# A change to a kernel

A Trainium2 kernel in raw Bass. Each change is traced through the code before it is run; then its result is given, and at the end why.

## The inputs

From the reference program:

~~~python
D_MODEL = 1024
BATCH = 1
SEQ = 256
DEPTH = 1
HEAD_DIM = 64
N_FOX_HEADS = 8
N_DSA_HEADS = 8
N_IDX_HEADS = 4
IDX_DIM = 64
TOPK_MAX = 256
Q_BLOCK = 128
N_BUCKETS = 32
MAX_DISTANCE = 128
D_FF = 4 * D_MODEL
EPS = 1e-6
FOX_W = N_FOX_HEADS * HEAD_DIM
DSA_W = N_DSA_HEADS * HEAD_DIM
SPLIT_SIZES = [
    FOX_W, FOX_W, FOX_W,
    N_FOX_HEADS,
    DSA_W, DSA_W, DSA_W,
    N_IDX_HEADS * IDX_DIM,
    IDX_DIM,
    N_IDX_HEADS,
    D_MODEL, D_MODEL,
]
D_IN = int(sum(SPLIT_SIZES))
SPLIT_POINTS = [int(v) for v in np.cumsum(SPLIT_SIZES)[:-1]]
DEPTH_2 = 2
N_MIXERS = 3
D_FF_2 = 2816
LN_EPS = 1e-5
DEEPNORM_ALPHA = (2 * DEPTH_2) ** 0.25
DEEPNORM_BETA = (8 * DEPTH_2) ** -0.25
A_HEADS = 8
A_HEAD_DIM = D_MODEL // A_HEADS
MOBA_BLOCK = 256
MOBA_TOPK = 3
MOBA_Q_CHUNK = 32
REL_BUCKETS = 32
REL_MAX_EXACT = REL_BUCKETS // 2
REL_MAX_DIST = 128
POOL_WINDOWS = (2, 4, 8, 16)
POOL_GROUP = D_MODEL // len(POOL_WINDOWS)
C_HEADS = 4
C_HEAD_DIM = D_MODEL // C_HEADS
def setup_inputs(seed=0):
    out = dict(first_inputs(seed))
    for name, value in second_inputs(seed + 1).items():
        if name != "x":
            out[name + "_2"] = value
    return out
def setup_inputs(seed=0):
    import zlib
    import numpy as np
    out = dict(_drawn_inputs(seed))
    spreads = {}
    factors = {'g_norm1': 4.212,
     'b_forget': 6.509,
     'g_norm2': 4.159,
     'g_final': 8.031,
     'rel_bias_2': 5.203}
    for name, (base, spread) in spreads.items():
        noise = np.random.default_rng([zlib.crc32(name.encode()), seed]).standard_normal(out[name].shape)
        drawn = base * np.exp(spread * noise) if base else spread * noise
        out[name] = __import__('jax').numpy.asarray(drawn.astype(out[name].dtype))
    for name, factor in factors.items():
        out[name] = (out[name] * factor).astype(out[name].dtype)
    return out
~~~

## The kernel

This version passes the check below. Parts that the changes do not touch are left out, as marked.

~~~python
from contextlib import ExitStack
import numpy as np
import concourse.bass as bass
from concourse import mybir
P = 128
TOK = 2
D = 1024
KT = D // P
HALF = 512
F32 = mybir.dt.float32
F32R = mybir.dt.float32r
ALU = mybir.AluOpType
# ... lines 13 to 16 left out
NF = 8
DH = 64
# ... lines 19 to 41 left out
REV = 384
# ... lines 43 to 59 left out
    for part in range(2):
# ... lines 61 to 102 left out
BLOCKS = block_order()
MM_NO = {blk: i + 1 for i, blk in enumerate(BLOCKS)}
# ... lines 105 to 144 left out
TURN = {k: i for i, k in enumerate(k for k in ORDER if not by_feature(k))}
# ... lines 146 to 163 left out
def turn_banks_before():
    last, out = [None, None], {}
    for k in ORDER:
# ... lines 167 to 169 left out
        elif FEATURE_NO[k] % 2:
            out[k] = tuple(last)
            last = [k, k]
    return out
TURNED_BEFORE = turn_banks_before()
def feature_kts(key):
# ... lines 176 to 184 stand in the diff
def build(nc, t, out):
    with ExitStack() as ctx:
        def sb(name, shape, dt=F32):
            return ctx.enter_context(nc.sbuf_tensor(name, shape, dt))
        def bank(name):
            return ctx.enter_context(nc.psum_tensor(name, [P, HALF], F32))
        def sem(name):
            return ctx.enter_context(nc.semaphore(name))
        RAW = sb("RAW", [P, 2, 2048])
        WH = sb("WH", [P, 2, 4096], F32R)
        WL = sb("WL", [P, 2, 4096], F32R)
        AHL = sb("AHL", [P, KT, 512], F32R)
        AH, AL = AHL[:, :, 0:256], AHL[:, :, 256:512]
        hid_at = (nc.sbuf_base + 31) // 32 * 32
        HH = sb("HH", [P, 16, 256], F32R)
        HL = sb("HL", [P, 16, 256], F32R)
        X = sb("X", [P, TOK, D])
        Z = sb("Z", [P, TOK, D])
        ROWS = sb("ROWS", [P, 2, D])
        TAB = sb("TAB", [P, 8, TABW])
        ADA = sb("ADA", [P, 4, D])
# ... lines 206 to 208 left out
        PR = sb("PR", [P, 2, REV])
# ... lines 210 to 214 left out
        IDENT = sb("IDENT", [P, P])
        TRI = sb("TRI", [P, P])
        FLIP = sb("FLIP", [P, P])
        ONES = sb("ONES", [P, P])
# ... lines 219 to 225 left out
        COLS = sb("COLS", [P, 32])
        CC = COLS[:, 24:32]
        SCALE = sb("SCALE", [P, KT])
        SHIFT = sb("SHIFT", [P, KT])
# ... lines 230 to 235 left out
        RS = sb("RS", [P, TOK])
        SUMS = sb("SUMS", [P, TOK, 2])
        SQ = sb("SQ", [P, TOK, 2])
        MEAN = sb("MEAN", [P, TOK, 2])
        NHALF = sb("NHALF", [P, 1])
        NM = sb("NM", [P, 2, 2])
        SM = sb("SM", [P, 2, 2])
        RC = sb("RC", [P, 2, 2])
# ... lines 244 to 250 stand in the diff
        SIG = over("SIG", [P, 4, TOK, HALF], 8192)
        QF, KF = (over(n, [P, NF, 256], 16384 + 8192 * i) for i, n in enumerate(("QF", "KF")))
        IDXS = over("IDXS", [P, REV], 8192)
        QM = over("QM", [P, MH, 256], 0)
        KM = over("KM", [P, MH, 256], 8192)
        VM = over("VM", [P, TOK, D], 16384)
        YM = over("YM", [P, TOK, D], 24576)
        UU = over("UU", [P, TOK, D], 8192)
        POOLM = over("POOLM", [P, 4, TOK, 256], 24576)
        QI = PT[:, :, :].rearrange("p a b -> p (a b)")[:, 0:512].rearrange("p (a b) -> p a b", a=2)
        KI = PT[:, 1, 128:384]
        REVROW = PR[0:8, 1, :]
        JUNK = [buf[:, :, :].rearrange("p a b -> p (a b)")[:, 0:HALF] for buf in (PT, PR)]
        ROWCOL = TMP[0:32, 0, 0:P]
        RAW1 = TAB[:, :, :].rearrange("p a b -> p (a b)")
        XT = PIECE[:, :, :].rearrange("p a b -> p (a b)").rearrange("p (k n) -> p k n", n=256)
        MOD = ROWS[:, :, :].rearrange("p a b -> p (a b)").rearrange("p (k n) -> p k n", n=256)
        VD = Z[:, :, 0:512]
        VF = Z[:, :, 512:1024]
        YA = ROWS
        REVD = nc.dram_tensor("rev_rows", [2, 8, REV], F32, kind="Internal").ap()
        UPP = ctx.enter_context(nc.psum_tensor("UPP", [P, TOK, HALF], F32))
        UP = [UPP[:, i, :] for i in range(TOK)]
        Y = [[bank(f"Y{i}{h}") for h in range(2)] for i in range(TOK)]
        TBB = ctx.enter_context(nc.psum_tensor("TBB", [P, 2, HALF], F32))
        TB = [TBB[:, i, :] for i in range(2)]
        SB = Y[0]
        PTB = Y[1][0]
# ... lines 279 to 286 stand in the diff
        wl_done = sem("wl_done")
        mm_done = sem("mm_done")
        w_taken = sem("w_taken")
        up_copied = sem("up_copied")
# ... lines 291 to 293 left out
        tr_done = sem("tr_done")
# ... lines 295 to 322 left out
        scale_done = sem("scale_done")
        mod_done = sem("mod_done")
        mod_high = sem("mod_high")
        mod_low = sem("mod_low")
        acc_done = sem("acc_done")
# ... lines 328 to 333 left out
        in_x = [sem("in_x0"), sem("in_x1")]
        in_c = sem("in_c")
        in_small = sem("in_small")
        in_rel = sem("in_rel")
# ... lines 338 to 349 stand in the diff
        in_tab = sem("in_tab")
        uu_done = sem("uu_done")
        in_pool = sem("in_pool")
        out_ready = sem("out_ready")
# ... lines 354 to 356 left out
        def taps(u, tile_end):
            _, _, width, kts = UNITS[u]
            quarter = width * kts // 4
            return quarter_no(u, (tile_end + quarter - 1) // quarter - 1)
# ... lines 361 to 364 left out
        for n, (u, tok) in enumerate(WIDES):
# ... lines 366 to 399 left out
        def slot_free(u, q):
# ... lines 401 to 403 left out
            return (mm_done, MM_NO[u - 2, 1]) if n == 4 else (w_taken, 3 * (u - 2) + n)
        last_bout = UNIT[("bout", 1)]
        def raw_half(u, half):
# ... lines 407 to 417 stand in the diff
                return bout_in[half], 32
            n = u + 1 - (u > last_bout)
            return raw_in[half], 32 * (n - (u > 1) - (u > 3))
# ... lines 421 to 432 left out
        def _(sp):
            gu, dn = t["ffn_w_gu_2"], t["ffn_w_down_2"]
            def src(name):
# ... lines 436 to 445 left out
                    "dn": lambda: (dn[i, j], 0), "moba": lambda: (t["a_w_in_2"][0], name[1] * HALF),
                    "aout": lambda: (t["a_w_out_2"][0], 0), "bin": lambda: (t["b_w_in_2"][0], 0),
                    "bout": lambda: (t["b_w_out_2"][0], 0),
# ... lines 449 to 466 stand in the diff
                dst = raw_half(u, half)[:, 0:n]
                if name[0] == "misc":
                    w = t["w_in"].rearrange("(k p) n -> p k n", p=P)[:, 4 * half:4 * half + 4, :]
                    d = dst.rearrange("p (k n) -> p k n", k=4)
                    return [(d[:, :, 0:N_I], w[:, :, OFF_I:OFF_I + N_I]),
                            (d[:, :, N_I:MISC], w[:, :, OFF_F:OFF_F + NF])]
                if name[0] == "grp":
                    w = t["b_w_group_2"][0]
                    return [(dst[:, 512 * g:512 * g + 512].rearrange("p (k n) -> p k n", k=2),
                             w[2 * half + g].rearrange("(k p) n -> p k n", p=P)) for g in range(2)]
                if name[0] == "gu":
                    m, c = src(name)
                    w = m.rearrange("(k p) n -> p k n", p=P)[:, 4 * half:4 * half + 4, :]
                    d = dst.rearrange("p (k g n) -> p k g n", k=4, g=2)
                    return [(d[:, :, g, :], w[:, :, g * DFF2 + c:g * DFF2 + c + GC]) for g in range(2)]
                if kind == "wide":
                    m, c = src(name)
                    w = m.rearrange("(k p) n -> p k n", p=P)
                    d = dst.rearrange("p (k n) -> p k n", k=4)
                    return [(d[:, 2 * g:2 * g + 2, :],
                             w[:, 4 * half + 2 * g:4 * half + 2 * g + 2, c:c + HALF]) for g in range(2)]
                m, _ = src(name)
                k0 = {("dn", 4): 14, ("dn", 5): 18}.get((name[0], name[-1]),
                                                        0 if name[0] == "br" else 4 * name[-1])
                k0 += (kts // 2) * half
                w = m.rearrange("(k p) n -> p k n", p=P)
                d = dst.rearrange("p (k n) -> p k n", n=D)
                if kts == 4:
                    return [(d[:, g, :], w[:, k0 + g, :]) for g in range(2)]
                return [(d[:, 0, 512 * g:512 * g + 512], w[:, k0, 512 * g:512 * g + 512]) for g in range(2)]
            def raw_load(u, half):
                for dd, ss in raw_parts(u, half):
# ... lines 499 to 512 stand in the diff
            for u in range(2, len(UNITS)):
                for half in range(2):
# ... lines 515 to 523 stand in the diff
                        before = {4: 2, last_bout + 1: last_bout - 1}.get(u, u - 1)
                        sp.wait_ge(wl_done, quarter_no(before, 2 * half + 1))
                    raw_load(u, half)
            for tok in range(TOK):
                for h in range(2):
                    s = slice(h * HALF, (h + 1) * HALF)
                    sp.wait_ge(out_ready, 2 * tok + h + 1)
                    sp.dma_start(out[0, tok * P:(tok + 1) * P, s], X[:, tok, s]).then_inc(out_done, 16)
            sp.wait_ge(out_done, 32 * TOK)
        @block.gpsimd
        def _(gp):
            seq = [0]
            def step(ins):
                seq[0] += 1
                ins.then_inc(g_seq, 1)
                gp.wait_ge(g_seq, seq[0])
            step(gp.memset(IDENT[:, :], 0.0))
# ... lines 541 to 557 left out
            def table_read(n):
                gp.wait_ge(rev_out, 16 * (n + 1))
                gp.wait_ge(w_taken, 4)
# ... lines 561 to 573 left out
            wada = t["w_ada"].rearrange("(k p) n -> p k n", p=P)
# ... lines 575 to 581 left out
            gp.wait_ge(mod_low, KT)
            pieces(0, 2)
            step(gp.memset(ADA[:, 0:2, :], 0.0))
            gp.dma_start(ADA[0:1, :, :], t["b_ada"][2 * D:6 * D].rearrange("(o a n) -> o a n", o=1, a=4)
# ... lines 586 to 591 left out
            gp.wait_ge(pad_done, 3)
            gp.memset(KF[64:65, :, :], 1.0).then_inc(pad_done, 1)
            pieces(2, 4)
            gp.wait_ge(pad_done, 4)
# ... lines 596 to 602 stand in the diff
            gp.wait_ge(tr_done, TURN[("y", 1, 0)] + 1)
            gp.dma_start(ROWS[:, 0, :], t["g_norm2"].partition_broadcast(P)).then_inc(in_rows, 16)
            gp.dma_start(ROWS[:, 1, :], t["g_final"].partition_broadcast(P)).then_inc(in_rows, 16)
            rsqrt(1, EPS)
            pieces(PIECES + 2, 32)
            rsqrt(2, EPS)
            def rows(before, layer, j):
                gp.wait_ge(tmp_v, TMP_V[(before, 1, 1)])
                gp.dma_start(ROWS[:, 0, :], t["ln_g_2"][layer, j].partition_broadcast(P)).then_inc(in_rows, 16)
                gp.dma_start(ROWS[:, 1, :], t["ln_b_2"][layer, j].partition_broadcast(P)).then_inc(in_rows, 16)
# ... lines 613 to 623 left out
            gp.dma_start(ADA[:, 0, :], t["b_scale_2"][0].partition_broadcast(P)).then_inc(in_pool, 16)
            rsqrt(6, LN_EPS / ALPHA ** 2)
            gp.wait_ge(mm_done, MM_NO[UNIT[("dn", 2, 5)], 1])
# ... lines 627 to 632 left out
        def _(pe):
# ... lines 634 to 637 left out
            def quarters(u, tok, end):
                if tok == 0:
                    pe.wait_ge(wl_done, taps(u, end))
            def quarter_taken(mm, u, tok, end):
                _, _, width, kts = UNITS[u]
                if tok == 1 and end < width * kts and end % (width * kts // 4) == 0:
                    mm.then_inc(w_taken, 1)
            def wide(u, tok, chain=None, turns=None, head=None):
# ... lines 646 to 649 left out
                for k in range(kts):
# ... lines 651 to 658 left out
                    mm = three(dst[:, 0:width], AH[:, k, ts], AL[:, k, ts], WH[:, u % 2, w], WL[:, u % 2, w],
                               k == 0, k == kts - 1)
                    quarter_taken(mm, u, tok, (k + 1) * width)
                mm.then_inc(mm_done, 1)
            def feature(u, part, inner=None):
# ... lines 664 to 669 left out
                for k, block in order:
                    if k == 0:
# ... lines 672 to 675 left out
                        else:
                            pe.wait_ge(*up_emptied[up_before[u, part][block]])
# ... lines 678 to 681 left out
                    mm = pe.matmul(banks[:, block, 256:512], WL[:, u % 2, w], AH[:, k, :], start=False,
# ... lines 683 to 685 left out
                mm.then_inc(mm_done, 1)
            def deep(u, tok, ah, al, k0, first, last, product, turns=None, banks=None, ks=None):
# ... lines 688 to 700 left out
                for k, h in steps:
# ... lines 702 to 706 left out
                    mm = three(dst[h][:, :], ah[:, k0 + k, ts], al[:, k0 + k, ts], WH[:, u % 2, w],
# ... lines 708 to 710 left out
                    elif (k, h) == (kts - 1, 0):
                        mm.then_inc(half_done, 1)
                if ks[-1] == kts - 1:
                    mm.then_inc(mm_done, 1)
# ... lines 715 to 719 left out
            def turn(key, blocks, source, order=IDENT):
# ... lines 721 to 725 left out
                for i in range(blocks):
                    mm = pe.transpose(dst[:, i * P:(i + 1) * P], source[:, i * P:(i + 1) * P], order[:, :])
                mm.then_inc(tr_done, 1)
# ... lines 729 to 754 left out
            def turn_probs(a):
# ... lines 756 to 758 left out
                for i in range(3):
                    mm = pe.transpose(PTB[:, i * P:(i + 1) * P], PR[:, a % 2, i * P:(i + 1) * P], IDENT[:, :])
                mm.then_inc(pt_tr, 1)
# ... lines 762 to 779 left out
            pe.transpose(bank_of(("col",))[:, 0:32], ROWCOL[:, :], IDENT[0:32, 0:32]).then_inc(tr_done, 1)
            pe.wait_ge(g_seq, CONSTANTS)
            pe.wait_ge(cmr_done, 1)
            def rev_row(n):
                dst = bank_of(("tab", n))
                pe.matmul(dst[0:8, 0:REV], REL[0:NB + 1, :], ONEHOT[:, :], start=True, stop=True
                          ).then_inc(tr_done, 1)
            def ada_sum(c, col):
                dst = bank_of(("ada", c))
                pe.matmul(dst[:, :], ONES[:, :], ADA[:, col // 2, (col % 2) * HALF:(col % 2 + 1) * HALF],
                          start=True, stop=True).then_inc(tr_done, 1)
# ... lines 791 to 822 stand in the diff
                               raw_half(u, k // 4)[:, o:o + width], start=k == 0, stop=k == KT - 1)
                quarter_taken(mm, u, tok, (k + 1) * width)
                if k == KT - 1:
                    mm.then_inc(mm_done, 1)
            def opening(u, toks, ks):
                width = UNITS[u][2]
                for k in ks:
                    for tok in toks:
                        if tok == 0:
                            pe.wait_ge(mod_low, k + 1)
                        quarters(u, tok, (k + 1) * width)
                        ts, w = slice(tok * P, (tok + 1) * P), slice(k * width, (k + 1) * width)
                        mm = three(up_bank(u, tok)[:, 0:width], AH[:, k, ts], AL[:, k, ts], WH[:, u, w], WL[:, u, w],
                                   k == 0, k == KT - 1)
                        quarter_taken(mm, u, tok, (k + 1) * width)
# ... lines 838 to 872 stand in the diff
            pe.wait_ge(lf_done, 2)
            pe.matmul(dst[0:NF, 0:P], LFS[:, 0, :], TRI[:, :], start=True, stop=True)
            pe.matmul(dst[0:NF, P:256], LFS[:, 1, :], TRI[:, :], start=True, stop=False)
            pe.matmul(dst[0:NF, P:256], LFS[:, 0, :], ONES[:, :], start=False, stop=True).then_inc(tr_done, 1)
            ready(("qi", 1))
            for h in range(NI):
                if h >= 2:
                    pe.wait_ge(tmp_s, TMP_S["qf", h - 2])
                r = slice(64 * (h % 2), 64 * (h % 2) + 64)
                pe.matmul(IDX[h][:, 0:P], QI[r, h // 2, 0:P], KI[r, 0:P], start=True, stop=True)
                mm = pe.matmul(IDX[h][:, P:REV], QI[r, h // 2, P:256], KI[r, 0:256], start=True, stop=True)
                mm.then_inc(idx_done, 1)
# ... lines 885 to 944 left out
            def up_phase(units, blocks, chain, buf, late):
                first = UNIT[units[0]]
                for u, tok in [blk for blk in WIDES if first <= blk[0] < first + len(units)]:
# ... lines 948 to 952 left out
                    opening = chain and u < first + 2
# ... lines 954 to 1030 left out
            def pooled(tok, half):
                dst = bank_of(("pool", tok, half))
                pe.wait_ge(uu_done, tok + 1)
                for i in range(4):
                    cb = 4 * half + i
                    ch = slice(cb * P, (cb + 1) * P)
                    mm = pe.matmul(dst[:, i * P:(i + 1) * P], UU[:, tok, ch], POOLM[:, cb // 2, tok, tok * P:(tok + 1) * P],
                                   start=True, stop=tok == 0)
                    if tok:
                        n = max(WINDOWS)
                        mm = pe.matmul(dst[:, i * P:i * P + n], UU[:, 0, ch], POOLM[:, cb // 2, 0, P:P + n],
                                       start=False, stop=True)
                mm.then_inc(tr_done, 1)
            def grouped(tok, half):
# ... lines 1045 to 1047 left out
                for g in (2 * half, 2 * half + 1):
                    for k in range(2):
# ... lines 1050 to 1052 left out
                        mm = three(Y[tok][g // 2][:, (g % 2) * 256:(g % 2 + 1) * 256], HH[:, 2 * g + k, ts],
                                   HL[:, 2 * g + k, ts], WH[:, u % 2, w], WL[:, u % 2, w], k == 0, k == 1)
                        quarter_taken(mm, u, tok, o + 256)
                if half:
                    mm.then_inc(mm_done, 1)
# ... lines 1058 to 1075 left out
            for tok in range(TOK):
                for g in range(2):
                    ready(("g", tok, g))
                    deep(UNIT[("bout", g)], tok, AH, AL, 4 * g, g == 0, g == 1, "bout",
                         {(0, 1): ("g", 1, Z), (1, 1): ("c4", 0, X)}.get((tok, g)))
            ffn(3, "c4", None)
        @block.scalar
        def _(act):
            seq = [0]
            def step(ins):
                seq[0] += 1
                ins.then_inc(s_seq, 1)
                act.wait_ge(s_seq, seq[0])
            def round_unit(u, quarters=range(4)):
                if u >= len(UNITS):
                    return
                _, _, width, kts = UNITS[u]
                n = width * kts // 4
# ... lines 1094 to 1100 stand in the diff
            def high(key, dst, n):
                act.wait_ge(tr_done, TURN[key] + 1)
                act.copy(dst, TB[TURN[key] % 2][:, 0:n].rearrange("p (k n) -> p k n", n=dst.shape[2])
                         ).then_inc(th_done, 1)
# ... lines 1105 to 1111 left out
            def squares(name, tok, rms):
                src, bias = (X, 0.0) if rms else (Z, MEAN[:, tok, 1:2])
                act.wait_ge(sums_done, 2 * CHAIN[name] + tok - 1)
                for h in range(2):
                    ins = act.activation(JUNK[h], src[:, tok, h * HALF:(h + 1) * HALF], ACT.Square,
                                         bias=bias, scale=D ** -0.5, accum_out=SQ[:, tok, h:h + 1])
                ins.then_inc(sq_done, 1)
# ... lines 1119 to 1126 left out
            def taken_heads(key, dst, ts):
                act.wait_ge(tr_done, TURN[key] + 1)
                for r in range(2):
                    ins = act.copy(dst[0:DH, r:NF:2, ts],
                                   TB[TURN[key] % 2][r * DH:(r + 1) * DH, 0:HALF].rearrange("p (k n) -> p k n", n=P))
                ins.then_inc(tr_free[TURN[key] % 2], 1)
            def taken_pairs(key, ts):
                act.wait_ge(tr_done, TURN[key] + 1)
                for r in range(2):
                    s = slice(r * DH, (r + 1) * DH)
                    ins = act.copy(QDS[r][s, :, ts], TB[TURN[key] % 2][s, 0:HALF].rearrange("p (k n) -> p k n", n=P))
                ins.then_inc(tr_free[TURN[key] % 2], 1)
            def taken(key, dst, n):
                act.wait_ge(tr_done, TURN[key] + 1)
# ... lines 1141 to 1144 left out
            def index_in(tok):
                key = ("qi", tok)
                ts = slice(tok * P, (tok + 1) * P)
                act.wait_ge(tr_done, TURN[key] + 1)
                act.copy(QI[:, :, ts], TB[TURN[key] % 2][:, 0:2 * P].rearrange("p (a n) -> p a n", a=2))
                act.copy(KI[:, ts], TB[TURN[key] % 2][:, 2 * P:3 * P]).then_inc(tr_free[TURN[key] % 2], 1)
            def probs(a):
# ... lines 1152 to 1155 left out
                for tok, lo, hi in ((0, 0, P), (1, P, REV)):
                    ins = act.activation(PR[:, a % 2, lo:hi], z[:, lo:hi], ACT.Exp,
                                         bias=NM[:, a % 2, tok:tok + 1], accum_out=SM[:, a % 2, tok:tok + 1])
                ins.then_inc(p_done, 1)
# ... lines 1160 to 1180 left out
            for tok in range(TOK):
                act.wait_ge(in_x[tok], 16)
                for h in range(2):
                    ins = act.activation(Z[:, tok, h * HALF:(h + 1) * HALF], X[:, tok, h * HALF:(h + 1) * HALF], ACT.Square,
                                         scale=D ** -0.5, accum_out=SQ[:, tok, h:h + 1])
                ins.then_inc(sq_done, 1)
            for tok in range(TOK):
                act.wait_ge(rs_done, tok + 1)
                act.activation(Z[:, tok, :], X[:, tok, :], ACT.Copy, scale=RS[:, tok:tok + 1]
# ... lines 1190 to 1193 left out
            def mod_highs(pair):
                act.wait_ge(scale_done, pair + 1)
                for k in (2 * pair, 2 * pair + 1):
                    act.activation(AH[:, k, :], XT[:, k, :], ACT.Identity, bias=SHIFT[:, k:k + 1],
                                   scale=SCALE[:, k:k + 1]).then_inc(mod_high, 1)
            mod_highs(0)
# ... lines 1200 to 1206 stand in the diff
                b = TURN[("qi", tok)]
                act.wait_ge(tr_done, b - 1)
                act.copy(TMP[:, b % 2, 0:320], up_bank(0, tok)[:, 0:320])
                act.copy(TMP[:, b % 2, 320:384], up_bank(0, tok)[:, 256:320]).then_inc(tmp_s, 1)
            round_unit(2, (0,))
# ... lines 1212 to 1215 left out
            round_unit(2, (1,))
# ... lines 1217 to 1219 left out
            def query_in(tok):
                b = TURN[("qf", tok)]
                act.wait_ge(mm_done, 2 + tok + 1)
                act.wait_ge(tr_done, b - 1)
# ... lines 1224 to 1239 left out
            for u in range(2, 11):
                name = UNITS[u][0]
                for tok in range(TOK):
# ... lines 1243 to 1247 left out
                    if name[0] in places:
                        act.wait_ge(mm_done, 2 * u + tok + 1)
                        b = TURN[(name[0], tok)]
                        act.wait_ge(tr_done, b - 1)
                        act.activation(TMP[:, b % 2, :], up_bank(u, tok)[:, :], ACT.Copy,
                                       scale=1.0).then_inc(tmp_s, 1)
                    elif name[0] in ("vd", "vf"):
                        act.wait_ge(mm_done, 2 * u + tok + 1)
                        act.copy((VD if name[0] == "vd" else VF)[:, tok, :], up_bank(u, tok)[:, :]
                                 ).then_inc(up_copied, 1)
                    else:
                        act.wait_ge(mm_done, 2 * u + tok + 1)
# ... lines 1260 to 1302 left out
            def up_phase(units, nblk, func, chain, late):
                first = UNIT[units[0]]
                n = P * nblk
                for u, tok in [blk for blk in WIDES if first <= blk[0] < first + len(units)]:
                    opening = chain and u < first + 2
# ... lines 1308 to 1316 left out
                    if not by_feature(key):
                        act.wait_ge(mm_done, MM_NO[u, tok])
# ... lines 1319 to 1322 left out
                    else:
                        f = FEATURE_NO[key]
                        act.wait_ge(mm_done, MM_NO[u, tok])
                        act.wait_ge(tr_done, turned[f % 2])
# ... lines 1327 to 1368 left out
            for n, (u, tok) in enumerate(blk for blk in WIDES if UNITS[blk[0]][0][0] == "moba"):
# ... lines 1370 to 1381 left out
                act.wait_ge(mm_done, MM_NO[u, tok])
                if c < 4:
                    b = TURN[("moba", c, tok)]
                    act.wait_ge(tr_done, b - 1)
# ... lines 1386 to 1424 left out
            def pool_input(tok):
                act.wait_ge(mm_done, MM_NO[UNIT[("bin", 1)], tok])
                act.copy(UU[:, tok, 0:HALF], Y[tok][0][:, :])
                act.copy(UU[:, tok, HALF:D], Y[tok][1][:, :]).then_inc(uu_done, 1)
# ... lines 1429 to 1446 left out
        def _(ve):
            seq = [0]
            def step(ins):
                seq[0] += 1
                ins.then_inc(v_seq, 1)
                ve.wait_ge(v_seq, seq[0])
            def split_unit(u, quarters=range(4)):
                if u >= len(UNITS):
                    return
                _, _, width, kts = UNITS[u]
                n = width * kts // 4
                for q in quarters:
                    ve.wait_ge(wh_done, quarter_no(u, q))
                    o = slice(q * n, (q + 1) * n)
                    ve.tensor_tensor(WL[:, u % 2, o], raw_half(u, q // 2)[:, (q % 2) * n:(q % 2 + 1) * n],
                                     WH[:, u % 2, o].bitcast(F32), ALU.subtract).then_inc(wl_done, 1)
# ... lines 1463 to 1475 left out
            def plain(key, dst, rows, n):
                ve.wait_ge(tr_done, TURN[key] + 1)
# ... lines 1478 to 1503 left out
            def centre(tok, rms, gain):
                for h in range(2):
                    s = slice(h * HALF, (h + 1) * HALF)
                    if rms:
                        ins = ve.tensor_tensor(Z[:, tok, s], X[:, tok, s], gain[:, s], ALU.mult)
                    else:
                        ins = ve.scalar_tensor_tensor(X[:, tok, s], Z[:, tok, s], MEAN[:, tok, 0:1], gain[:, s],
                                                      ALU.subtract, ALU.mult)
                step(ins)
            def scaled(name, tok, rms, dst, offset, signal):
                ve.wait_ge(rs_done, 2 * CHAIN[name] + tok + 1)
                src = Z if rms else X
                for h in range(2):
                    s = slice(h * HALF, (h + 1) * HALF)
                    if offset is None:
                        ins = ve.tensor_scalar(dst[:, tok, s], src[:, tok, s], RS[:, tok:tok + 1], None, ALU.mult)
                    else:
                        ins = ve.scalar_tensor_tensor(dst[:, tok, s], src[:, tok, s], RS[:, tok:tok + 1],
                                                      offset[:, s], ALU.mult, ALU.add)
                    ins.then_inc(signal, 1)
            def norms(name, unit, begin, rms, gain, offset, dst, turned=True):
# ... lines 1525 to 1533 left out
                split_unit(u, (2, 3))
# ... lines 1535 to 1537 left out
                split_unit(u + 1, (0,))
                centre(1, rms, gain)
                split_unit(u + 1, (1, 2))
                scaled(name, 1, rms, dst, offset, signal)
                split_unit(u + 1, (3,))
            ve.wait_ge(g_seq, CONSTANTS)
            ve.tensor_copy(CMR[:, 0:P], CM[:, P:TABW])
            ve.tensor_copy(CMR[:, P:REV], CM[:, :])
            ve.tensor_copy(FLIPR[:, :], FLIP[:, :])
            ve.tensor_copy(IDR[:, :], IDENT[:, :]).then_inc(cmr_done, 1)
            ve.wait_ge(tr_done, TURN[("col",)] + 1)
# ... lines 1549 to 1573 stand in the diff
                q = slice(2 * pair, 2 * pair + 2)
                step(ve.tensor_tensor(SCALE[:, q], Y[0][p][:, 2:4], COLS[:, 8 + 2 * pair:10 + 2 * pair], ALU.add))
                ve.tensor_tensor(SHIFT[:, q], Y[0][p][:, 0:2], COLS[:, q], ALU.add)
                ve.tensor_tensor(SCALE[:, q], SCALE[:, q], COLS[:, 16 + 2 * pair:18 + 2 * pair], ALU.mult
                                 ).then_inc(scale_done, 1)
            def modulated(pair):
                ve.wait_ge(scale_done, pair + 1)
                for k in (2 * pair, 2 * pair + 1):
                    ve.tensor_scalar(MOD[:, k, :], XT[:, k, :], SCALE[:, k:k + 1], SHIFT[:, k:k + 1],
                                     ALU.mult, ALU.add).then_inc(mod_done, 1)
            def mod_lows(pair):
                for k in (2 * pair, 2 * pair + 1):
                    ve.wait_ge(mod_done, k + 1)
                    ve.wait_ge(mod_high, k + 1)
                    ve.tensor_tensor(AL[:, k, :], MOD[:, k, :], AH[:, k, :].bitcast(F32), ALU.subtract
                                     ).then_inc(mod_low, 1)
# ... lines 1590 to 1608 stand in the diff
                    i = piece[0]
                    if i >= 32:
                        return
                    if i == 0:
                        ve.wait_ge(in_bias, 16)
                    ve.wait_ge(in_piece[i % 2], 16 * (i // 2 + 1))
                    dst = ADA[:, i // KT, :]
                    ve.scalar_tensor_tensor(dst, PIECE[:, i % 2, :], CC[:, i % KT:i % KT + 1], dst,
                                            ALU.mult, ALU.add).then_inc(piece_used, 1)
                    ve.wait_ge(piece_used, i + 1)
                    piece[0] += 1
            def forget_in(tok):
                ve.wait_ge(tmp_s, tok + 1)
                ve.tensor_scalar(WI[:, tok, :], up_bank(0, tok)[:, 320:324], NI ** -0.5, None, ALU.mult)
# ... lines 1623 to 1627 left out
            def index_scores():
                for h in range(NI):
                    ve.wait_ge(r_done, h + 1)
                    for tok, lo, hi in ((0, 0, P), (1, P, REV)):
                        r, w = PR[:, 0, lo:hi], WI[:, tok, h:h + 1]
                        if h == 0:
                            ins = ve.tensor_scalar(IDXS[:, lo:hi], r, w, 0.0, ALU.mult, ALU.add)
                        else:
                            ins = ve.scalar_tensor_tensor(IDXS[:, lo:hi], r, w, IDXS[:, lo:hi],
                                                          ALU.mult, ALU.add)
                    ins.then_inc(r_used, 1)
# ... lines 1639 to 1659 left out
            ve.wait_ge(tr_done, TURN[("F",)] + 1)
# ... lines 1661 to 1697 left out
            def weighted(b, tok, banks):
                ve.wait_ge(mm_done, MM_NO[UNIT[("br", b)], tok])
                ve.wait_ge(sig_done, 2 * (1 - b) + tok + 1)
                for h in range(2):
                    g = SIG[:, 2 * (1 - b) + h, tok, :]
                    z = Z[:, tok, h * HALF:(h + 1) * HALF] if b == 0 else g
                    ins = ve.tensor_tensor(z, banks[h][:, :], g, ALU.mult)
                ins.then_inc(br_read, 1)
                n = 2 * (1 - b) + tok + 1
                ve.wait_ge(br_read, n)
                for h in range(2 if b == 0 else 0):
                    s = slice(h * HALF, (h + 1) * HALF)
                    ve.tensor_tensor(Z[:, tok, s], Z[:, tok, s], SIG[:, h, tok, :], ALU.add).then_inc(tmp_v, 1)
# ... lines 1711 to 1737 left out
            def gated(u, tok, gate):
                ve.wait_ge(mm_done, MM_NO[u, tok])
                for h in range(2):
                    s = slice(h * HALF, (h + 1) * HALF)
                    ins = ve.tensor_tensor(Z[:, tok, s], Y[tok][h][:, :], gate[:, s], ALU.mult)
                ins.then_inc(y_free[tok], 1)
                ve.wait_ge(y_free[tok], DEEP["wout" if gate is ADA_G1 else "mlp"] + 1)
                ve.tensor_tensor(X[:, tok, :], X[:, tok, :], Z[:, tok, :], ALU.add).then_inc(sums_done, 1)
# ... lines 1746 to 1757 left out
            def up_phase(units, nblk, square, chain, late):
                first = UNIT[units[0]]
                for u, tok in [blk for blk in WIDES if first <= blk[0] < first + len(units)]:
                    opening = chain and u < first + 2
# ... lines 1762 to 1772 left out
                    if by_feature(key):
# ... lines 1774 to 1780 left out
                        if square:
                            ve.wait_ge(fs_done, FEATURE_NO[key] + 1)
                            ve.scalar_tensor_tensor(tmp, tg, 0.0, tg, ALU.max, ALU.mult).then_inc(tmp_v, 1)
                        else:
                            ve.wait_ge(tg_done, LIT_NO[key])
                            ve.tensor_tensor(tmp[:, 0:n], tg[:, 0:n], tg[:, n:2 * n], ALU.mult).then_inc(tmp_v, 1)
                    else:
                        b = TURN[key]
                        ve.wait_ge(tg_done, LIT_NO[key])
                        ve.wait_ge(tr_done, b - 1)
                        other = tg[:, 0:n] if square else up_bank(u, tok)[:, n:2 * n]
                        ve.tensor_tensor(TMP[:, b % 2, 0:n], tg[:, 0:n], other, ALU.mult).then_inc(tmp_v, 1)
# ... lines 1793 to 1821 left out
            def layer_norm(name, unit, product, factor, rows, turned=True, banks=Y):
                def begin(tok):
                    for h in range(2):
                        if h or turned or tok == 0:
                            ve.wait_ge(mm_done, MM_NO[UNIT[unit], tok])
# ... lines 1827 to 1829 left out
                        ins = ve.scalar_tensor_tensor(Z[:, tok, s], banks[tok][h][:, :], factor, X[:, tok, s],
                                                      ALU.mult, ALU.add, accum_out=SUMS[:, tok, h:h + 1])
                    ins.then_inc(y_free[tok], 1)
                    ve.wait_ge(y_free[tok], DEEP[product] + 1)
                    s0, s1 = SUMS[:, tok, 0:1], SUMS[:, tok, 1:2]
                    ve.tensor_scalar(MEAN[:, tok, 1:2], s0, s1, -D ** -1.5, ALU.add, ALU.mult).then_inc(sums_done, 1)
# ... lines 1836 to 1883 left out
            def pool_scaled(tok):
                ve.wait_ge(mm_done, MM_NO[UNIT[("grp",)], tok])
# ... lines 1886 to 1943 left out
~~~

## The check

Each version is built for the chip and then run in the instruction-level simulator with its race detector on. The run must end, and the outputs must be finite and agree with the reference within bounds. A version can fail by a data race, a semaphore race, a deadlock, NaN or inf, wrong values, a read of memory that it has not written, or a refusal by the build. The simulator fills memory that was never written with NaN and refuses most reads of bytes that still belong to an earlier tile.

## Change 1, to the kernel above

~~~diff
--- before.py
+++ after.py
@@ -176,9 +176,9 @@
     n = 2 if key[0] == "up" else 1
     k0 = key_kt(key) + n * key[-1]
     return slice(k0, k0 + n)
-OPENING = {(1, 2): 1, (1, 3): 2}
+OPENING = {(1, 3): 1}
 def quarter_no(u, q):
-    return OPENING[u, q] if u < 2 else 4 * u + q - 5
+    return OPENING[u, q] if u < 2 else 4 * u + q - 6
 ITEMS = [("f", h) for h in range(NF)] + [("d", h) for h in range(NF)] + [("m", h) for h in range(MH)]
 DEEP = {n: i for i, n in enumerate(["wout", "mlp", "f0", "aout", "f1", "f2", "bout", "f3"])}
 CHAIN = {n: i for i, n in enumerate(["h", "c1", "c2", ("f", 0), "c3", ("f", 1), ("f", 2), "c4", ("f", 3)])}
@@ -244,7 +244,7 @@
         def over(name, shape, at):
             return nc.alloc_sbuf_tensor_at(name, shape, F32, offset=hid_at + at)
         WADA = over("WADA", [P, KT, 2, HALF], 0)
-        RAW2 = over("RAW2", [P, 2048], 0)
+        RAW3 = over("RAW3", [P, 2048], 0)
         QDE, KD = (over(n, [P, 4, 256], 4096 * i) for i, n in enumerate(("QDE", "KD")))
         QDO = TG[:, :, :].rearrange("p a n -> p (a n)").rearrange("p (k n) -> p k n", n=256)
         QDS = (QDE, QDO)
@@ -279,8 +279,7 @@
         OB = Y[1][1]
         IDX = [Y[0][0], Y[0][1], Y[1][0], Y[1][1]]
         raw_in = [sem("raw_in0"), sem("raw_in1")]
-        raw1_in = sem("raw1_in")
-        raw2_in = sem("raw2_in")
+        raw1_in = [sem(f"raw1_in{i}") for i in range(4)]
         raw3_in = [sem("raw3_in0"), sem("raw3_in1")]
         bout_in = [sem("bout_in0"), sem("bout_in1")]
         wh_done = sem("wh_done")
@@ -338,12 +337,11 @@
         wide_sum = sem("wide_sum")
         wide_read = sem("wide_read")
         ada_done = sem("ada_done")
-        in_wada = [sem(f"in_wada{i}") for i in range(KT)]
+        in_wada = [[sem(f"in_wada{i}{j}") for j in range(2)] for i in range(KT)]
         wada_used = sem("wada_used")
         wada_read = sem("wada_read")
         in_piece = [sem("in_piece0"), sem("in_piece1")]
         piece_used = sem("piece_used")
-        in_last = sem("in_last")
         in_bias = sem("in_bias")
         in_rows = sem("in_rows")
         rev_out = sem("rev_out")
@@ -407,11 +405,13 @@
             if u == last_bout:
                 return (RAW1, PIECE[:, :, :].rearrange("p a b -> p (a b)"))[half]
             if u == 3:
-                return (Z, ROWS)[half][:, :, :].rearrange("p a b -> p (a b)")
-            return (RAW1, RAW2)[half] if u == 1 else RAW[:, half, :]
+                return (RAW3, ROWS[:, :, :].rearrange("p a b -> p (a b)"))[half]
+            if u == 1:
+                return (RAW1, Z[:, :, :].rearrange("p a b -> p (a b)"))[half]
+            return RAW[:, half, :]
         def raw_landed(u, half):
             if u == 1:
-                return (raw1_in, raw2_in)[half], 32
+                return raw1_in[2 * half + 1], 16
             if u == 3:
                 return raw3_in[half], 32
             if u == last_bout:
@@ -449,18 +449,14 @@
                 }[k]()
             wada = t["w_ada"].rearrange("(k p) n -> p k n", p=P)[:, :, 0:2 * D].rearrange(
                 "p k (a n) -> p k a n", a=2)
-            def ada_half(h):
-                for k in range(KT - 1):
-                    if h:
-                        sp.wait_ge(*((wada_read, 1) if k == 0 else (wada_used, k)))
-                    sp.dma_start(WADA[:, k, :, :], wada[:, k, :, h * HALF:(h + 1) * HALF]).then_inc(in_wada[k], 16)
-                if h:
-                    sp.wait_ge(acc_done, 2)
-                for pair in range(2):
-                    s = slice(pair * 2 * P, (pair + 1) * 2 * P)
-                    sp.dma_start(WADA[:, KT - 1, :, s],
-                                 wada[:, KT - 1, :, h * HALF + pair * 2 * P:h * HALF + (pair + 1) * 2 * P]
-                                 ).then_inc((in_wada[KT - 1], in_last)[pair], 16)
+            def ada_quarter(st):
+                c = slice((st % 2) * 2 * P, (st % 2 + 1) * 2 * P)
+                for k in range(KT):
+                    if st >= 2:
+                        sp.wait_ge(*((wada_read, st - 1) if k == 0 else (acc_done, st - 1) if k == KT - 1 else
+                                     (wada_used, (KT - 2) * (st - 2) + k)))
+                    sp.dma_start(WADA[:, k, :, c], wada[:, k, :, st * 2 * P:(st + 1) * 2 * P]
+                                 ).then_inc(in_wada[k][st % 2], 16)
             def raw_parts(u, half):
                 name, kind, width, kts = UNITS[u]
                 n = width * kts // 2
@@ -499,14 +495,20 @@
                     sp.dma_start(dd, ss).then_inc(raw_landed(u, half)[0], 16)
             for tok in range(TOK):
                 sp.dma_start(X[:, tok, :], t["x"][0, tok * P:(tok + 1) * P, :]).then_inc(in_x[tok], 16)
-            ada_half(0)
+            def first_query(part):
+                dd, ss = raw_parts(1, part // 2)[part % 2]
+                sp.dma_start(dd, ss).then_inc(raw1_in[part], 16)
+            ada_quarter(0)
             raw_load(0, 0)
-            raw_load(1, 0)
-            ada_half(1)
+            first_query(0)
+            ada_quarter(1)
+            first_query(1)
+            ada_quarter(2)
             raw_load(0, 1)
-            sp.wait_ge(wada_read, 2)
-            sp.wait_ge(wada_used, KT - 1)
-            raw_load(1, 1)
+            sp.wait_ge(tr_done, TURN["h", 1, 1] + 1)
+            first_query(2)
+            ada_quarter(3)
+            first_query(3)
             sp.dma_start(BF[:, :], t["b_forget"].partition_broadcast(P)).then_inc(in_small, 16)
             sp.dma_start(REL[0:NB, :], t["rel_bias"]).then_inc(in_small, 16)
             sp.dma_start(ONEHOT[:, :], t["onehot"]).then_inc(in_small, 16)
@@ -515,9 +517,12 @@
                     if u == last_bout:
                         sp.wait_ge(*((y_done, 2 * NF + MH), (piece_used, 32))[half])
                     elif u == 3:
-                        sp.wait_ge(*((tr_done, TURN["h", 1, 1] + 1), (mod_low, KT))[half])
                         if half:
+                            sp.wait_ge(mod_low, KT)
                             sp.wait_ge(mm_done, MM_NO[0, 1])
+                        else:
+                            sp.wait_ge(wada_read, 4)
+                            sp.wait_ge(wada_used, 3 * (KT - 2) + 1)
                     elif u == 2:
                         sp.wait_ge(*((w_taken, 2), (mm_done, MM_NO[0, 1]))[half])
                     else:
@@ -596,7 +601,7 @@
             gp.wait_ge(*emptied(TURN[("F",)]))
             gp.dma_start(QF[64:65, :, :], FT[:, :]).then_inc(in_forget, 16)
             gp.dma_start(KF[96:97, :, :], FTN[:, :]).then_inc(in_forget, 16)
-            gp.wait_ge(wl_done, quarter_no(1, 3))
+            gp.wait_ge(wl_done, quarter_no(3, 1))
             for h in range(2):
                 gp.memset(QDS[h][64 * (1 - h):64 * (2 - h), :, :], 0.0).then_inc(pad_done, 1)
             pieces(4, PIECES + 2)
@@ -791,32 +796,32 @@
             def constant_products(n, dst):
                 for _ in range(n):
                     pe.matmul(dst[:, 0:REV], IDR[:, :], CMR[:, :], start=True, stop=True)
-            def ada_begin(h):
-                for pair in range(2):
-                    if h:
-                        pe.wait_ge(scale_done, pair + 1)
-                    pe.matmul(Y[0][pair][:, 0:4], ONES[0:64, :], IDENT[0:64, 64:68], start=True, stop=False)
-                pe.wait_ge(in_wada[0], 16 * (h + 1))
-            def ada_first(pair, a):
-                for k in range(2):
-                    mm = pe.matmul(Y[0][pair][:, 2 * a + k:2 * a + k + 1],
-                                   WADA[:, 0, a, (2 * pair + k) * P:(2 * pair + k + 1) * P], CC[:, 0:1],
-                                   start=False, stop=False)
-                if pair and a:
-                    mm.then_inc(wada_read, 1)
-            def ada_columns(h, pair):
-                pe.wait_ge(acc_done, 2 * h + pair + 1)
+            def ada_first(st):
+                if st >= 2:
+                    pe.wait_ge(scale_done, st - 1)
+                pe.matmul(Y[0][st % 2][:, 0:4], ONES[0:64, :], IDENT[0:64, 64:68], start=True, stop=False)
+                pe.wait_ge(in_wada[0][st % 2], 16 * (st // 2 + 1))
                 for a in range(2):
                     for k in range(2):
-                        c = 4 * h + 2 * pair + k
-                        mm = pe.matmul(Y[0][pair][:, 2 * a + k:2 * a + k + 1], ADA[:, a, c * P:(c + 1) * P],
+                        o = (st % 2) * 2 * P + k * P
+                        mm = pe.matmul(Y[0][st % 2][:, 2 * a + k:2 * a + k + 1], WADA[:, 0, a, o:o + P], CC[:, 0:1],
+                                       start=False, stop=False)
+                mm.then_inc(wada_read, 1)
+            def ada_columns(st):
+                pe.wait_ge(acc_done, st + 1)
+                for a in range(2):
+                    for k in range(2):
+                        c = 2 * st + k
+                        mm = pe.matmul(Y[0][st % 2][:, 2 * a + k:2 * a + k + 1], ADA[:, a, c * P:(c + 1) * P],
                                        ONES[:, 0:1], start=False, stop=a == 1 and k == 1)
                 mm.then_inc(ada_done, 1)
             def opening_raw(u, tok, k):
                 if tok == 0:
                     pe.wait_ge(mod_done, k + 1)
-                if k % 4 == 0:
-                    pe.wait_ge(*raw_landed(u, k // 4))
+                if u == 1 and k % 2 == 0:
+                    pe.wait_ge(raw1_in[k // 2], 16)
+                elif u == 0 and k % 4 == 0:
+                    pe.wait_ge(*raw_landed(0, k // 4))
                 width = UNITS[u][2]
                 o = (k % 4) * width
                 mm = pe.matmul(up_bank(u, tok)[:, 0:width], MOD[:, k, tok * P:(tok + 1) * P],
@@ -838,35 +843,26 @@
                         if k == KT - 1:
                             mm.then_inc(mm_done, 1)
             pe.wait_ge(*emptied(TURN[("col",)]))
-            ada_begin(0)
-            for pair in range(2):
-                for a in range(2):
-                    ada_first(pair, a)
             for tok in range(TOK):
                 pe.wait_ge(xhat_done, tok + 1)
                 chain_turns("h", tok, Z)
-            constant_products(12, UP[0])
-            for pair in range(2):
-                ada_columns(0, pair)
-            for k in range(4):
-                for tok in range(TOK):
-                    opening_raw(0, tok, k)
-            ada_begin(1)
-            for k in range(4):
-                for tok in range(TOK):
-                    opening_raw(1, tok, k)
-                    if k < 2:
-                        ada_first(k, tok)
-            ada_columns(1, 0)
-            ada_columns(1, 1)
-            for k in range(4, KT):
-                for tok in range(TOK):
-                    opening_raw(0, tok, k)
+            ada_first(0)
+            ada_columns(0)
+            for st in range(4):
+                for k in (2 * st, 2 * st + 1):
+                    for tok in range(TOK):
+                        opening_raw(0, tok, k)
+                if st < 3:
+                    ada_first(st + 1)
+                    for k in (2 * st, 2 * st + 1):
+                        for tok in range(TOK):
+                            opening_raw(1, tok, k)
+                    ada_columns(st + 1)
             pe.wait_ge(in_small, 48)
             rev_row(0)
-            opening(1, (0,), range(4, KT))
+            opening(1, (0,), range(6, KT))
             from_tmp(("qi", 0), 3)
-            opening(1, (1,), range(4, KT))
+            opening(1, (1,), range(6, KT))
             from_tmp(("qi", 1), 3)
             from_tmp(("qf", 0), 4)
             dst = bank_of(("F",))
@@ -1094,7 +1090,7 @@
                 for q in quarters:
                     if u >= 3:
                         act.wait_ge(*slot_free(u, q))
-                    if q % 2 == 0:
+                    if q % 2 == 0 or q == quarters[0]:
                         act.wait_ge(*raw_landed(u, q // 2))
                     act.copy(WH[:, u % 2, q * n:(q + 1) * n], raw_half(u, q // 2)[:, (q % 2) * n:(q % 2 + 1) * n]
                              ).then_inc(wh_done, 1)
@@ -1200,7 +1196,7 @@
             mod_highs(1)
             mod_highs(2)
             mod_highs(3)
-            round_unit(1, (2, 3))
+            round_unit(1, (3,))
             taken(("tab", 0), REVROW[:, :], REV)
             for tok in range(TOK):
                 act.wait_ge(mm_done, tok + 1)
@@ -1549,25 +1545,20 @@
             ve.tensor_copy(COLS[:, :], TB[TURN[("col",)] % 2][:, 0:32]).then_inc(tr_free[TURN[("col",)] % 2], 1)
             ve.wait_ge(*emptied(TURN[("col",)]))
             step(ve.tensor_scalar(COLS[:, 8:16], COLS[:, 8:16], 1.0, None, ALU.add))
-            def ada_sums(h):
-                acc = ADA[:, 0:2, h * HALF:(h + 1) * HALF]
-                for k in range(1, KT - 1):
-                    ve.wait_ge(in_wada[k], 16 * (h + 1))
+            def ada_sums(st):
+                acc = ADA[:, 0:2, st * 2 * P:(st + 1) * 2 * P]
+                c = slice((st % 2) * 2 * P, (st % 2 + 1) * 2 * P)
+                for k in range(1, KT):
+                    ve.wait_ge(in_wada[k][st % 2], 16 * (st // 2 + 1))
                     if k == 1:
-                        ins = ve.tensor_scalar(acc, WADA[:, k, :, :], CC[:, k:k + 1], None, ALU.mult)
+                        ins = ve.tensor_scalar(acc, WADA[:, k, :, c], CC[:, k:k + 1], None, ALU.mult)
                     else:
-                        ins = ve.scalar_tensor_tensor(acc, WADA[:, k, :, :], CC[:, k:k + 1], acc, ALU.mult, ALU.add)
-                    ins.then_inc(wada_used, 1)
-                    if h and k == KT - 3:
-                        mod_lows(0)
-                    ve.wait_ge(wada_used, (KT - 2) * h + k)
-                for pair in range(2):
-                    s = slice(pair * 2 * P, (pair + 1) * 2 * P)
-                    k = KT - 1
-                    ve.wait_ge((in_wada[k], in_last)[pair], 16 * (h + 1))
-                    ins = ve.scalar_tensor_tensor(acc[:, :, s], WADA[:, k, :, s], CC[:, k:k + 1], acc[:, :, s],
-                                                  ALU.mult, ALU.add)
-                    ins.then_inc(acc_done, 1)
+                        ins = ve.scalar_tensor_tensor(acc, WADA[:, k, :, c], CC[:, k:k + 1], acc, ALU.mult, ALU.add)
+                    if k == KT - 1:
+                        ins.then_inc(acc_done, 1)
+                    else:
+                        ins.then_inc(wada_used, 1)
+                        ve.wait_ge(wada_used, (KT - 2) * st + k)
             def scales(pair):
                 p = pair % 2
                 ve.wait_ge(ada_done, pair + 1)
@@ -1590,19 +1581,13 @@
             ada_sums(0)
             for h in range(2):
                 ve.wait_ge(*emptied(TURN[("h", 1, h)]))
-            scales(0)
-            modulated(0)
-            scales(1)
-            modulated(1)
-            ada_sums(1)
-            mod_lows(1)
-            scales(2)
-            modulated(2)
-            scales(3)
-            modulated(3)
-            mod_lows(2)
-            mod_lows(3)
-            split_unit(1, (2, 3))
+            for st in range(4):
+                scales(st)
+                modulated(st)
+                if st < 3:
+                    ada_sums(st + 1)
+                mod_lows(st)
+            split_unit(1, (3,))
             piece = [0]
             def modulation(n):
                 for _ in range(n):
~~~

### Trace

1. Hunks in order.
- OPENING keeps only (1,3); `quarter_no` becomes 4u+q-6 (wl_done, wh_done counts).
- RAW2 becomes RAW3, offset 0 of the HH overlay.
- `raw1_in` becomes four semaphores; `raw2_in`, `in_last` go; `in_wada[k][j]` doubles to 16.
- `raw_half`: unit 1 uses (RAW1, Z), unit 3 uses (RAW3, ROWS); `raw_landed(1, half)` is `raw1_in[2*half+1]`, 16.
- SP: `ada_quarter(st)`, `first_query(part)`, new order, new unit 3 waits.
- GpSimd: QDS memsets wait for `quarter_no(3, 1)`.
- PE: `ada_first(st)`, `ada_columns(st)` on Y[0][st%2]; `constant_products(12, ...)` removed; `opening` over k 6..7.
- ACT: landing wait on the first quarter; `round_unit(1, (3,))`.
- DVE: `ada_sums(st)`, new loop, `split_unit(1, (3,))`.

2. Quarter numbers. (1,3) is 1, (2,0) is 2, (3,1) is 7: contiguous. `opening(1, ..., range(6, KT))` calls `taps(1, 3584)`: quarter 1024, (3584+1023)//1024-1 = 3; k=7 gives 5119//1024-1 = 3. Only key (1,3) is looked up. `before` is 2 for u=4, and u=2, 3 take their own branches. ACT waits `raw1_in[3]` at 16, the DMA for k 6,7 in Z[1024:2048]. The w_taken count per unit stays three, since `quarter_taken` fires by k only.

3. wada_used counts. Each `ada_sums(st)` adds 6 (k=1..6) and one acc_done. SP overwriting columns c at st=2 waits wada_read 1, wada_used k, acc_done 1: all of `ada_sums(0)` and `ada_first(0)`. At st=3: wada_read 2, wada_used 6+k, acc_done 2, which belong to st=1. Every DVE increment is followed by its own wait, so the values are stepped through one at a time. `in_wada[k][j]` gets its second DMA only after the reader of the first, so 16 and 32 are unambiguous.

4. Deadlock? PE order: turns, ada_first(0), ada_columns(0), raw(0; 0,1), ada_first(1), raw(1; 0,1), columns(1), raw(0; 2,3), ada_first(2), raw(1; 2,3), columns(2), raw(0; 4,5), ada_first(3), raw(1; 4,5), columns(3), raw(0; 6,7). SP's quarter 2 needs wada_read 1 and acc_done 1, both dependent only on quarter 0. `raw_load(0, 1)` follows and is first needed at k=4. Quarter 3 needs wada_read 2 and acc_done 2, dependent on quarter 1 and mod_done 2. DVE's `ada_sums(3)` comes after scales(2), which needs columns(2), needing raw1_in[1], issued early. `mod_lows(st)` needs `mod_highs(st)`, which needs scale_done st+1. No cycle forms.

5. PSUM Y[0][p]. `ada_first(st)` for st≥2 waits scale_done st-1, carried by the last instruction of scales(st-2), after the two PSUM reads on the in-order DVE queue. scales(st) waits ada_done st+1. ada_first(1) writes Y[0][1] while scales(0) reads Y[0][0], a different bank. Each bank is opened by one `start=True` matmul of zeros over columns 0:4, and later matmuls add; interleaved `opening_raw` targets UPP banks.

6. Z as unit 1's second half. Earlier readers are the "h" turns; SP waits `tr_done` ≥ `TURN["h",1,1]+1` before `first_query(2)`, and `first_query(3)` follows on the same queue. Later writers are VD and VF, `act.copy(... ).then_inc(up_copied, 1)` after `mm_done` 2u+tok+1. The last reader is DVE's `split_unit(1,(3,))`, giving wl_done 1; PE waits for it in `opening(1,(0,),...)` before any later unit's mm_done. PE's own raw reads of k 4,5 precede it. Ordered.

7. RAW3 over WADA. RAW3 covers bytes 0..8191; a WADA k slice is 2·512·4 = 4096 bytes, so k=0 and k=1. SP waits wada_read 4 (ada_first(3), last reader of k=0) and wada_used 19 = 6·3+1 (k=1 of `ada_sums(3)`). Both last readers are covered, and the DMAs into those slices landed before those reads.

8. Next users of those bytes: QDE at offset 0 and KD at 4096, 4096 bytes each. Readers of RAW3 are `round_unit(3,(0,1))` and `split_unit(3,(0,1))`, ending at wl_done 7. The memset now waits 7, which covers QDE[64:128]. Does it cover the other writers, `taken_pairs` into QDE and the copy into KD? They wait tr_done for a turn of the dsa query or key unit. If that unit is 3 or later, its matmuls waited `taps` for all of unit 3's quarters (wl_done 9) first. If it is unit 2, the turn and copy could precede unit 3's split. `query_in` waits mm_done 2+tok+1, so unit 1 is qf; the unit list for 2..10 is left out. In the old code unit 3's half 0 sat in Z, so vd and vf came at unit 3 or later, and unit 2 is one of `places` or a gate. The position of the `taken_pairs` call is left out, so the printed lines show no unordered write.

9. Can the later memset wait block? GpSimd reaches it after `emptied(TURN[("F",)])` and `pieces(2, 4)`. wl_done 7 needs split_unit(3,1) on DVE; if DVE's `modulation` needed piece 4 before that split, GpSimd would hold it back. The calls of `modulation` are left out. ACT's round of unit 3 waits `slot_free`, satisfied in the opening. PE's wait on pad_done is also left out. From the printed lines no cycle follows.

10. Removed `constant_products(12, UP[0])`: no waits or increments inside, and `pe.wait_ge(cmr_done, 1)` stands earlier. `opening_raw` starts its group at k=0 with `start=True`. With `ada_first(0)` moved after the turns, CC is still guarded by `emptied(("col",))`.

11. DVE neighbours. In `ada_sums`, k=7 follows the wait on k=6; the next quarter writes a disjoint ADA slice, and `ada_columns(st)` reads columns 256st..256st+255 after acc_done st+1. `modulated` waits scale_done; scales(0) follows the `emptied` waits for XT. GpSimd's memset of ADA[:, 0:2] follows mod_low KT, which follows columns(3) through scales(3). TAB (RAW1) is refilled after w_taken 4; old and new order both give unit 0's first two increments before unit 1's only in the old one, so the order is recounted next.

12. w_taken order. New PE order: unit 0 k=1 (1), unit 1 k=1 (2), unit 0 k=3 (3), unit 1 k=3 (4), unit 0 k=5 (5), unit 1 k=5 (6). Old order: u0 k1, u0 k3, u1 k1, u1 k3, u0 k5, u1 k5. Value 4 still means unit 1 k=3 is done, so `table_read` holds. Value 2 changed. SP's unchanged line for u=2, half 0 is `sp.wait_ge(w_taken, 2)`, then `raw_load(2, 0)` overwrites RAW[:, 0, :], where unit 0's k 0..3 sit. It used to mean unit 0 k=3; now it means only k=1.

13. Does another SP wait close it? Before that load SP ran `ada_quarter(3)`: wada_read 2 is ada_first(1), before raw(0; 2,3). `wada_used` 6+k and acc_done 2 come from `ada_sums(1)`, which follows only scales(0). The tr_done wait is earlier still. Nothing SP waits on follows `opening_raw(0, tok, 2)` or k=3. Those matmuls read RAW[:, 0, 2w:4w], and unit 2's DMAs write all 2048 columns of that half. The increments assume unit 0's width is MISC (at least 324, plus 8), for which end % (2·width) == 0 at k=1,3,5 regardless. The write and the reads are unordered on every schedule.

14. Weighing. The certain fault is the unit 2 half 0 DMA against PE's reads of unit 0 at k=2,3, early in the run, before the open points of steps 8 and 9. The race detector is expected to report it ahead of any wrong value: a data race is forecast.

Verdict before the run: it fails with a data race (chance of passing: 6 in 100).

### Result

The version failed with a data race.

~~~text
RaceCondition: Single-core race (core 0)
READ(RAW) without proper synchronization with prior op WRITE(RAW) that updates raw_in0 to 48, but this READ only waited on raw_in0 >= 32. The prior op is SDMA packets on HWDGE queue of SP (qSPDynamicHW) engines 0,1,2,3,4,5,6,7,8,9,10,11,12,13,14,15 (#45 on engine 0).
Prior Instruction I-129 :  SP DMACopy wait:S[w_taken]>=2 out=[dt.float32@RAW_set:[[4096, 128], [512, 2], [1, 512]]] in=[dt.float32@in_w_in_set+512:[[5452, 128], [697856, 2], [1, 512]]] queue=qSPDynamicHW mode=Copy oob_is_err=True cce_op=AluOpType.bypass single_packet=False ant_dge_precooked=True  update:S[raw_in0]+=16
Current Instruction I-1102 :  PE Matmult wait:S[mod_done]>=3 out=[dt.float32@UPP_set:[[1024, 128], [1, 332]]] in=[dt.float32@RAW_set+664:[[4096, 128], [1, 332]], dt.float32@ROWS_set+512:[[2048, 128], [1, 128]]] start_tensor_calc=False stop_tensor_calc=False tile_size=(128, 128) tile_position=(0, 0) 
~~~

## Trying a fix

Steps 12 and 13 found it. I-129 is unit 2's first half-0 DMA, waiting `w_taken` >= 2 and raising `raw_in0` to 48; I-1102 is PE's unit 0 read at k=2 (offset 664 = 2 x 332), counted on 32. Unit 0's k=3 now gives value 3.

~~~diff
--- before.py
+++ after.py
@@ -525,5 +525,5 @@
                             sp.wait_ge(wada_used, 3 * (KT - 2) + 1)
                     elif u == 2:
-                        sp.wait_ge(*((w_taken, 2), (mm_done, MM_NO[0, 1]))[half])
+                        sp.wait_ge(*((w_taken, 3), (mm_done, MM_NO[0, 1]))[half])
                     else:
                         before = {4: 2, last_bout + 1: last_bout - 1}.get(u, u - 1)
~~~

Value 3 is raised by unit 0's k=3, `tok` 1 matmul, after every PE read of `RAW[:, 0, :]`. It needs only DMAs that SP issued earlier, so no deadlock is added. `table_read` still has its value 4. The remaining risk is a fault hidden behind this race: the new users of the `RAW3` bytes, or the later `QDS` memset, whose surrounding lines are partly left out. A pass is likely. Chance of passing: 80 in 100.

The patched version passed the check.

The run confirms that `(w_taken, 3)` removes the race in the simulator; the patched version was not run on a chip. The patch cures the fault and gives up no part of the change, only an overlap of the load with unit 0's k=2 and 3 that was never safe.

The forecast's "It needs only DMAs that SP issued earlier" is false: `opening_raw` also waits for `mod_done`, which DVE raises. None of this waits for the load.

## Why change 1 failed

The rule comes from the code: `quarter_taken` adds 1 to a counter shared by all units, so a value of `w_taken` means only what PE's order makes it mean. Before the change PE ran unit 0's k 0..3 before any matmul of unit 1, and that order protected `RAW[:, 0, :]`.

The Trainium skill page "TensorE: Matmul & The Clock Gate" states that matmuls finish in program order, so the last reader's increment covers the earlier reads.

A chip is exposed as well (not run): engines are ordered only by semaphores, so a DMA landing early feeds unit 2's weights into unit 0's product.

The trace in hindsight. Steps 12 and 13 decided it, by the right cause; both `w_taken` orders recount correctly, and the message confirms width 332.

Step 3, "Every DVE increment is followed by its own wait", is false: the `acc_done` increment at k=7 has no DVE wait. Step 13, "follows only scales(0)", is false: `ada_sums(1)` also follows `modulated(0)`. Step 11's "old and new order both give unit 0's first two increments before unit 1's" contradicts its own ending: that holds in the old order only. Step 4's "both dependent only on quarter 0" is false for `wada_read` 1: `ada_first(0)` also stands behind the "h" turns, which wait for `xhat_done`. Step 5's "interleaved `opening_raw` targets UPP banks" is false for unit 1: its 512-column groups are open together with unit 0's 332-column groups, and `UPP` has only two banks of 512 columns. The lines of `up_bank` are left out; the patched version keeps them and passes. None of these changes a conclusion.

Steps 8 and 9 rested on left-out lines. The patched version keeps those lines and passes, so neither a race nor a hang arises there in the simulator. The source `in_w_in_set+512` makes unit 2 likely the fox key block, not a writer of QDE or KD.

To carry over. When a change reorders instructions that increment a shared counting semaphore, list which instruction now produces each value and recheck every wait on that semaphore, including the waits on lines the diff leaves untouched.
